# A change to a kernel

A Trainium2 kernel in Tile for eight cores. Each change is traced through the code before it is run; then its result is given, and at the end why.

## The inputs

From the reference program:

~~~python
D_MODEL = 1024
BATCH = 1
SEQ = 1024
DEPTH = 1
SB_HEADS = 8
SB_HEAD_DIM = 128
SB_WIDTH = SB_HEADS * SB_HEAD_DIM
SB_BLOCK = 128
GDN_HEADS = 8
GDN_HEAD_DIM = 128
GDN_WIDTH = GDN_HEADS * GDN_HEAD_DIM
GDN_CONV = 4
GDN_CHUNK = 64
PEER_HEADS = 8
PEER_N_KEYS = 128
PEER_N_EXPERTS = PEER_N_KEYS * PEER_N_KEYS
PEER_D_KEY = 256
PEER_HALF = PEER_D_KEY // 2
PEER_TOPK = 16
PEER_TOKEN_BLOCK = 128
IN_WIDTH = 3 * SB_WIDTH + 3 * GDN_WIDTH + GDN_WIDTH + 2 * GDN_HEADS + 2 * D_MODEL
EPS = 1e-6
kernel_name = "hybrid_stickbreak_gdn_peer_block"
_drawn_inputs = setup_float32
def setup_float32(seed: int = 0) -> dict:
    key = jax.random.key(0)
    ks = jax.random.split(key, 20)
    f32 = jnp.float32
    nrm = lambda k, shape, scale: jax.random.normal(k, shape, f32) * scale
    gain = lambda k, shape: 1.0 + 0.02 * jax.random.normal(k, shape, f32)
    dt = jnp.exp(jax.random.uniform(ks[7], (DEPTH, GDN_HEADS), f32, np.log(1e-3), np.log(1e-1)))
    return {
        "x": jax.random.normal(ks[0], (BATCH, SEQ, D_MODEL), f32),
        "mix_norm_w": gain(ks[1], (DEPTH, D_MODEL)),
        "w_in": nrm(ks[2], (DEPTH, D_MODEL, IN_WIDTH), D_MODEL ** -0.5),
        "sb_q_norm_w": gain(ks[3], (DEPTH, SB_HEAD_DIM)),
        "sb_k_norm_w": gain(ks[4], (DEPTH, SB_HEAD_DIM)),
        "gdn_conv_w": nrm(ks[5], (DEPTH, GDN_CONV, 3 * GDN_WIDTH), GDN_CONV ** -0.5),
        "gdn_a_log": jnp.log(jax.random.uniform(ks[6], (DEPTH, GDN_HEADS), f32, 1.0, 16.0)),
        "gdn_dt_bias": dt + jnp.log(-jnp.expm1(-dt)),
        "gdn_out_norm_w": gain(ks[8], (DEPTH, GDN_HEAD_DIM)),
        "w_branch_sb": nrm(ks[9], (DEPTH, SB_WIDTH, D_MODEL), SB_WIDTH ** -0.5),
        "w_branch_gdn": nrm(ks[10], (DEPTH, GDN_WIDTH, D_MODEL), GDN_WIDTH ** -0.5),
        "w_out": nrm(ks[11], (DEPTH, D_MODEL, D_MODEL), D_MODEL ** -0.5),
        "ffn_norm_w": gain(ks[12], (DEPTH, D_MODEL)),
        "peer_w_q": nrm(ks[13], (DEPTH, D_MODEL, PEER_HEADS * PEER_D_KEY), D_MODEL ** -0.5),
        "peer_keys1": nrm(ks[14], (DEPTH, PEER_HEADS, PEER_N_KEYS, PEER_HALF), PEER_HALF ** -0.5),
        "peer_keys2": nrm(ks[15], (DEPTH, PEER_HEADS, PEER_N_KEYS, PEER_HALF), PEER_HALF ** -0.5),
        "peer_u": nrm(ks[16], (DEPTH, PEER_N_EXPERTS, D_MODEL), D_MODEL ** -0.5),
        "peer_v": nrm(ks[17], (DEPTH, PEER_N_EXPERTS, D_MODEL), PEER_TOPK ** -0.5),
    }
def setup_float32(seed=0):
    import zlib
    import numpy as np
    out = dict(_drawn_inputs(seed))
    spreads = {}
    factors = {'mix_norm_w': 2.896,
     'sb_q_norm_w': 7.777,
     'sb_k_norm_w': 7.49,
     'gdn_out_norm_w': 4.96,
     'ffn_norm_w': 24.874}
    for name, (base, spread) in spreads.items():
        noise = np.random.default_rng([zlib.crc32(name.encode()), seed]).standard_normal(out[name].shape)
        drawn = base * np.exp(spread * noise) if base else spread * noise
        out[name] = __import__('jax').numpy.asarray(drawn.astype(out[name].dtype))
    for name, factor in factors.items():
        out[name] = (out[name] * factor).astype(out[name].dtype)
    return out
def setup_inputs():
    return {k: jnp.asarray(v).astype(jnp.bfloat16) for k, v in setup_float32(0).items()}
~~~

## The kernel

This version passes the check below. Parts that the changes do not touch are left out, as marked.

~~~python
import numpy as np
import ml_dtypes
import concourse.bass as bass
import concourse.tile as tile
from concourse import mybir
from contextlib import ExitStack
F32 = mybir.dt.float32
F32R = mybir.dt.float32r
BF = mybir.dt.bfloat16
I32 = mybir.dt.int32
U32 = mybir.dt.uint32
A = mybir.ActivationFunctionType
ALU = mybir.AluOpType
AX = mybir.AxisListType
ET = mybir.EngineType
S = 1024
D = 1024
P = 128
C = 128
NCH = 8
EPS = 1e-6
GROUPS = [list(range(8))]
HYPER = [(0, 1, 16), (1, 1, 8), (2, 1, 5), (3, 1, 4), (4, 1, 3), (5, 3, 2), (8, 8, 1)]
NCAND = 50
LNEXP = "natural_log_exp_and_others"
def input_shard_spec():
    ax = ("core_a", "core_b", "hbm")
    return {
        "gdn_a_log": (None, ax),
        "gdn_dt_bias": (None, ax),
        "peer_u": (None, ax, None),
        "peer_v": (None, ax, None),
    }
def _consts():
    j = np.arange(P)[:, None]
    i = np.arange(P)[None, :]
    out = [np.eye(P), (j == 0) * np.ones((P, P)), (j == 64) * np.ones((P, P)), (i >= j) * 1.0,
           np.where(j >= i, -1.0, 0.0), -np.ones((P, P)), (i > j) * 1.0, np.ones((P, P))]
    for lev in range(7):
        s = 1 << lev
        out.append(((i // (2 * s) == j // (2 * s)) & ((i // s) % 2 == 1) & ((j // s) % 2 == 0)) * 1.0)
    return np.stack(out, 1).astype(ml_dtypes.bfloat16)
class Region:
    def __init__(self, mem, lo, hi):
        self.mem, self.at, self.hi, self.rings = mem, lo * 1024, hi * 1024, {}
    def take(self, shape, dt):
        n = int(np.prod(shape[1:])) * (2 if dt == BF else 4)
        o = self.at
        self.at = (o + n + 31) // 32 * 32
        assert self.at <= self.hi, (self.at, self.hi)
        return o
    def tile(self, shape, dt, name, tag=None, ring=1):
        key = tag or name
        if key not in self.rings:
            self.rings[key] = [[self.take(shape, dt) for _ in range(ring)], 0]
        r = self.rings[key]
        o = r[0][r[1] % len(r[0])]
        r[1] += 1
        return self.mem.tile(shape, dt, name=name, tag=f"{name}_{o}", offset=o)
def kernel(tc, ins, outs, dbg=None):
# ... lines 61 to 63 left out
    def dump(name, ap):
        if dbg is not None and name in dbg:
            nc.gpsimd.dma_start(out=dbg[name][tuple(slice(None) for _ in ap.shape)], in_=ap)
    with ExitStack() as top:
        mem = top.enter_context(tc.sbuf_pool(name="mem", bufs=1))
        ps = top.enter_context(tc.psum_pool(name="ps", bufs=8))
        R = lambda lo, hi: Region(mem, lo, hi)
        def bank(dt=F32, n=512):
            return ps.tile([P, n], dt, name="bk", tag="bk")
        def exchange(dst, src, **kw):
            with tc.collective(replica_groups=GROUPS, shared_outs=[dst], sems=1) as cc:
                (sem,) = cc.sems
                inc = cc.remote_dma_broadcast_einops(dst, src, remote_sem=sem, **kw)
                cc.wait_inc(sem, 16, acquire=[dst])
        H = lambda hf: slice(hf * 512, hf * 512 + 512)
        ck = lambda ap: ap.rearrange("p (c t) -> p c t", t=C)
        top.enter_context(tc.manual_schedule(engines={ET.Activation, ET.SP, ET.PE, ET.DVE}))
        region_b = tc.manual_schedule(engines={ET.Pool})
        region_b.__enter__()
        P0, WD, PR = R(0, 14), R(14, 28), R(28, 62)
        XR = R(152, 198)
        WSC = R(126, 152)
        cst = nc.inline_tensor(_consts())
        cb = P0.tile([P, 15, P], BF, "cb")
        nc.sync.dma_start(out=cb[:, 0:1, :], in_=cst[:, 0:1, :])
        smr, smr2 = P0.tile([32, P], BF, "smr"), P0.tile([32, P], BF, "smr2")
        rows = lambda name: ins[name][0, :].rearrange("(k p) -> k p", p=P)
        ab16 = P0.tile([P, 8, 16], BF, "ab16")
        ad_r = P0.tile([P, 2], BF, "ad_r")
        xr = [XR.tile([P, D], BF, f"xr{t}") for t in range(8)]
        raws = {}
        order = [4096, 3072, 5120, 0, 1024, 2048, 6144]
        def load_w(off):
            raw = WSC.tile([P, 8, P], BF, "wraw", ring=3)
            nc.sync.dma_start(out=raw[:], in_=ins["w_in"][0, :, bass.ds(pid * P + off, P)].rearrange("(k p) c -> p k c", p=P))
            return raw
        ld_x = lambda eng, t: eng.dma_start(out=xr[t][:], in_=ins["x"][0, t * P:(t + 1) * P, :])
        ld_x(nc.scalar, 0)
        ld_x(nc.sync, 1)
# ... lines 103 to 113 left out
        for i, nm in enumerate(("gdn_a_log", "gdn_dt_bias")):
            nc.gpsimd.dma_start(out=ad_r[:, i:i + 1], in_=ins[nm][0:1, 0:1].to_broadcast([P, 1]), allow_slow_non_contiguous=True)
        for j in range(3):
            nc.gpsimd.dma_start(out=smr[8 + 4 * j:12 + 4 * j, :], in_=ins["gdn_conv_w"][0, :, bass.ds(pid * P + j * 1024, P)])
# ... lines 118 to 120 left out
        cf = P0.tile([P, 4, P], F32, "cf")
        selr = P0.tile([P, 2, P], F32R, "selr")
        onesr = P0.tile([P, P], F32R, "onesr")
        nonesr = P0.tile([P, P], F32R, "nonesr")
        idf, idb = cf[:, 0, :], cb[:, 0, :]
        nones, m_strict, onesb = cb[:, 5, :], cb[:, 6, :], cb[:, 7, :]
        lmask = lambda l: cb[:, 8 + l, :]
        eps = P0.tile([P, 1], F32, "eps")
        one = P0.tile([P, 1], F32, "one")
        nc.vector.memset(eps[:], EPS)
        nc.vector.memset(one[:], 1.0)
        nega = P0.tile([P, 1], F32, "nega")
        xoT = P0.tile([P, 8, P], BF, "xoT")
        sgT = WD.tile([P, 16, P], F32, "sgT")
        recvo = WD.tile([P, 8, P], BF, "recvo")
        recvg = WD.tile([P, 8, 2, P], BF, "recvg")
        qn = PR.tile([P, S], F32R, "qn")
        kn = PR.tile([P, S], F32R, "kn")
        vn = PR.tile([P, 8, P], BF, "vn")
        gqk = PR.tile([P, NCH, 2, C], F32R, "gqk")
        gv = PR.tile([P, S], F32R, "gv")
        zr = PR.tile([P, S], F32, "zr")
        gc = PR.tile([P, S], F32, "gc")
        beta = PR.tile([P, S], F32, "beta")
        nc.scalar.preload_act_table_set(LNEXP)
        XT = R(94, 126)
        xT = XT.tile([P, 8, S], F32R, "xT")
        LG = R(62, 94)
        MS = R(198, 206)
        ssq = P0.tile([P, 8], F32, "ssq")
        rs = P0.tile([P, 8], F32, "rs")
        rsb = MS.tile([P, S], F32, "rsb")
        nc.gpsimd.tensor_copy(cf[:, 0, :], idb)
        sm, sm2 = P0.tile([P, 8], F32, "sm"), P0.tile([P, 24], F32, "sm2")
        mw, cw = sm[:], sm2[:, 0:12].rearrange("p (j i) -> p j i", j=3)
        fw, qw, kw_, gow = sm2[:, 12:20], sm2[:, 20:21], sm2[:, 21:22], sm2[:, 22:23]
        ad = P0.tile([P, 2], F32, "ad")
        ab = P0.tile([P, 8, 2], BF, "ab")
        def load_x(t, on_act):
            b = bank(BF, 1024)
            for k in range(8):
                nc.tensor.transpose(b[:, k * P:(k + 1) * P], xr[t][:, k * P:(k + 1) * P], idb)
            (nc.scalar.copy if on_act else nc.vector.tensor_copy)(xT[:, :, t * P:(t + 1) * P], b[:].rearrange("p (k c) -> p k c", k=8))
        def sq_x(t):
            jk = WSC.tile([P, D], BF, "jk")
            nc.scalar.activation(out=jk[:], in_=xr[t][:], func=A.Square, accum_out=ssq[:, t:t + 1])
        def rs_of(hf):
            s4 = slice(hf * 4, hf * 4 + 4)
            nc.scalar.activation(out=rs[:, s4], in_=ssq[:, s4], func=A.Ln, scale=1.0 / D, bias=eps[:])
            nc.scalar.activation(out=rs[:, s4], in_=rs[:, s4], func=A.Exp, scale=-0.5)
        def rsb_of(hf):
            b = bank()
            for i in range(4):
                nc.tensor.matmul(b[:, i * P:(i + 1) * P], lhsT=rs[:, hf * 4 + i:hf * 4 + i + 1].to_broadcast([P, P]), rhs=idf, start=True, stop=True)
            nc.scalar.copy(rsb[:, H(hf)], b[:])
        def project(w, hf):
            b = bank()
            for k in range(8):
                nc.tensor.matmul(b[:], lhsT=w[:, k, :], rhs=xT[:, k, H(hf)], start=(k == 0), stop=(k == 7))
            return b
        def project_part(b, w, hf, ks):
            for k in ks:
                nc.tensor.matmul(b[:], lhsT=w[:, k, :], rhs=xT[:, k, H(hf)], start=(k == 0), stop=(k == 7))
        def conv_diag(j):
            dg = GP.tile([P, 4, P], F32R, "dg", ring=2)
            nc.gpsimd.tensor_tensor(out=dg[:], in0=idf.unsqueeze(1).to_broadcast([P, 4, P]), in1=cw[:, j, :].unsqueeze(2).to_broadcast([P, 4, P]), op=ALU.mult)
            return dg
        def scaled_w(off, pieces=1):
            raw = raws.pop(off)
            w = WSC.tile([P, 8, P], F32R, "wsc", ring=3)
            n = 8 // pieces
            for i in range(pieces):
                kk = slice(i * n, i * n + n)
                nc.gpsimd.tensor_tensor(out=w[:, kk], in0=raw[:, kk], in1=mw[:, kk].unsqueeze(2).to_broadcast([P, n, P]), op=ALU.mult)
            i = order.index(off) + 3
            if i < len(order):
                raws[order[i]] = load_w(order[i])
            return w
        GP = R(184, 198)
        HT = R(24, 28)
        ga = XR.tile([P, S], F32, "ga")
        ge = XR.tile([P, S], F32, "ge")
        G = XR.tile([P, S], F32R, "G")
        hTf = WSC.tile([P, 8, P], F32, "hTf")
        hTh = HT.tile([P, 8, P], BF, "hTh")
        ev = lambda dst, hf, b: nc.vector.tensor_tensor(out=dst, in0=b[:], in1=rsb[:, H(hf)], op=ALU.mult)
        def padded():
            gp = GP.tile([P, S + 4], F32R, "gp", ring=2)
            nc.gpsimd.memset(gp[:, 0:4].bitcast(F32), 0.0)
            return gp
        def ev_pad(gp, hf, b):
            ev(gp[:, 4 + hf * 512:4 + hf * 512 + 512], hf, b)
# ... lines 213 to 227 left out
        wab = WSC.tile([P, 8, P], F32R, "wsc", ring=3)
# ... lines 229 to 261 left out
        def conv(j, gp, dg, sl):
            for hf in range(2):
                b = bank()
                for i in range(4):
                    nc.tensor.matmul(b[:], lhsT=dg[:, i, :], rhs=gp[:, 1 + i + hf * 512:1 + i + hf * 512 + 512], start=(i == 0), stop=(i == 3))
                nc.scalar.activation(out=sl[:, H(hf)], in_=b[:], func=A.Silu)
        sl1, sl0 = LG.tile([P, S], F32, "sl1"), LG.tile([P, S], F32, "sl0")
# ... lines 269 to 281 left out
        rst = MS.tile([P, S], BF, "rst")
# ... lines 283 to 294 left out
        qraw, kraw = [LG.tile([P, S], F32, "qraw", ring=2) for _ in range(2)]
        vT = MS.tile([P, S], BF, "vT")
        def sb_ev(raw, w):
            for hf in range(2):
                ev(raw[:, H(hf)], hf, project(w, hf))
# ... lines 300 to 306 left out
        PB = R(152, 198)
        cols = PB.tile([P, 4, 8], F32, "cols")
        gb = PB.tile([16, C], F32, "gb")
# ... lines 310 to 314 left out
        def norm_sq(src, on_pool=False):
            sq = LG.tile([P, S], F32R, "sq", ring=2)
            if on_pool:
                nc.gpsimd.tensor_tensor(out=sq[:], in0=src, in1=src, op=ALU.mult)
            else:
                nc.scalar.activation(out=sq[:], in_=src, func=A.Square)
            return sq
        def norm(sq, src, dst, wcol, scale_in, view=lambda a: a):
            bs = [bank(), bank()]
            for hf in range(2):
                nc.tensor.matmul(bs[hf][:], lhsT=onesr[:], rhs=sq[:, H(hf)], start=True, stop=True)
            norm_tail(bs, src, dst, wcol, scale_in, view)
        def norm_r(bs, scale_in):
            r = norm_ln(bs, scale_in)
            nc.scalar.activation(out=r[:], in_=r[:], func=A.Exp, scale=-0.5)
            return r
        def norm_ln(bs, scale_in):
            r = LG.tile([P, S], F32, "rr", ring=2)
            for hf in range(2):
                nc.scalar.activation(out=r[:, H(hf)], in_=bs[hf][:], func=A.Ln, scale=scale_in, bias=eps[:])
            return r
        def norm_tail(bs, src, dst, wcol, scale_in, view=lambda a: a):
            r = norm_r(bs, scale_in)
            nc.vector.scalar_tensor_tensor(out=dst, in0=view(src), scalar=wcol, in1=view(r[:]), op0=ALU.mult, op1=ALU.mult)
        DT = PB.tile([P, 8, C], F32, "DT")
        egr = PB.tile([P, 8, C], F32, "egr")
        qe = PB.tile([P, 8, C], F32R, "qe")
# ... lines 342 to 345 left out
        nc.tensor.transpose(b[:, 0:16], gb[:], idf[0:16, 0:16])
        nc.vector.tensor_copy(cols[:, 0:2, :], b[:, 0:16].rearrange("p (a c) -> p a c", a=2))
        for c in range(8):
            nc.vector.tensor_scalar(out=DT[:, c, :], in0=gc[:, c * C:(c + 1) * C], scalar1=cols[:, 0, c:c + 1], scalar2=0.0, op0=ALU.subtract, op1=ALU.min)
        sb_ev(kraw, w_sbk)
        nc.vector.tensor_copy(xoT[:], xT[:, :, bass.ds(vpid * P, P)].bitcast(F32))
        nc.vector.tensor_tensor(out=hTf[:], in0=xoT[:], in1=rsb[:, bass.ds(vpid * P, P)].unsqueeze(1).to_broadcast([P, 8, P]), op=ALU.mult)
        norm(sq_k, sl1[:], gqk[:, :, 0, :], 1.0, 1.0, ck)
        w_sbv = scaled_w(order[5])
        nc.scalar.activation(out=DT[:], in_=DT[:], func=A.Exp)
        DTb = PB.tile([P, 8, C], F32, "DTb")
        nc.vector.tensor_tensor(out=DTb[:], in0=DT[:], in1=ck(beta[:]), op=ALU.mult)
        bs = [bank(), bank()]
        for hf in range(2):
            nc.tensor.matmul(bs[hf][:], lhsT=onesr[:], rhs=sq_q[:, H(hf)], start=True, stop=True)
        sq_q = norm_sq(qraw[:], True)
        wz = scaled_w(order[6])
        nc.gpsimd.tensor_tensor(out=hTh[:], in0=hTf[:], in1=mw.unsqueeze(2).to_broadcast([P, 8, P]), op=ALU.mult)
        nc.gpsimd.tensor_tensor(out=DT[:], in0=DT[:], in1=cf[:, 3, :].unsqueeze(1).to_broadcast([P, 8, C]), op=ALU.mult)
        bv0 = project(w_sbv, 0)
        bq = [bank(), bank()]
# ... lines 367 to 369 left out
        ev(vT[:, H(0)], 0, bv0)
        norm_tail(bs, sl0[:], gqk[:, :, 1, :], P ** -0.5, 1.0, ck)
        ev(vT[:, H(1)], 1, bv1)
        nc.scalar.activation(out=cols[:, 3, :], in_=cols[:, 0, :], func=A.Exp)
        nc.vector.tensor_tensor(out=cols[:, 2, :], in0=cols[:, 1, :], in1=cols[:, 3, :], op=ALU.mult)
        sq_k = norm_sq(kraw[:])
        qws = P0.tile([P, 1], F32, "qws")
        nc.vector.tensor_scalar(out=qws[:], in0=qw, scalar1=P ** -0.5, scalar2=kw_, op0=ALU.mult, op1=ALU.mult)
        att = PB.tile([P, 8, C], F32R, "att")
        nlt = PB.tile([P, 8, C], BF, "nlt")
        kbe = PB.tile([P, 8, P], F32R, "kbe")
        kwt = PB.tile([P, 8, P], F32R, "kwt")
        vb = PB.tile([P, 8, P], F32R, "vb")
        pair = {}
        def gdn_pair(c2):
            b = pair[c2] = bank()
            for i in range(2):
                c = c2 * 2 + i
                nc.tensor.matmul(b[:, i * 256:(i + 1) * 256], lhsT=gqk[:, c, 0, :], rhs=gqk[:, c, :, :], start=True, stop=True)
        def gdn_nlt(c2):
            cs = slice(c2 * 2, c2 * 2 + 2)
            bv = pair[c2][:].rearrange("p (c q t) -> p c q t", c=2, q=2)
            nc.vector.scalar_tensor_tensor(out=nlt[:, cs, :], in0=bv[:, :, 0, :], scalar=-1.0, in1=DTb[:, cs, :], op0=ALU.mult, op1=ALU.mult)
        def gdn_att(c2):
            cs = slice(c2 * 2, c2 * 2 + 2)
            bv = pair[c2][:].rearrange("p (c q t) -> p c q t", c=2, q=2)
            nc.vector.tensor_tensor(out=att[:, cs, :], in0=bv[:, :, 1, :], in1=DT[:, cs, :], op=ALU.mult)
        nat = {}
        def nat_mm(c2):
            b = nat[c2] = bank()
            for i in range(2):
                c = c2 * 2 + i
                nc.tensor.matmul(b[:, i * 256:i * 256 + P], lhsT=gqk[:, c, 0, :], rhs=idr, start=True, stop=True)
                nc.tensor.matmul(b[:, i * 256 + P:(i + 1) * 256], lhsT=gv[:, c * C:(c + 1) * C], rhs=idr, start=True, stop=True)
        def nat_scale(c2):
            kk = lambda i: nat[c2][:, i * 256:i * 256 + P]
            vv = lambda i: nat[c2][:, i * 256 + P:(i + 1) * 256]
            for i in range(2):
                c = c2 * 2 + i
                nc.vector.tensor_scalar(out=kbe[:, c, :], in0=kk(i), scalar1=cols[:, 2, c:c + 1], scalar2=None, op0=ALU.mult)
            for i in range(2):
                c = c2 * 2 + i
                nc.scalar.mul(out=kwt[:, c, :], in_=kk(i), mul=DT[:, c, C - 1:C])
                nc.scalar.mul(out=vb[:, c, :], in_=vv(i), mul=cols[:, 1, c:c + 1])
        PBS, MS2 = R(126, 152), R(198, 206)
        osb = PBS.tile([P, S], BF, "osb")
        geo = lambda c, j: (max(512 * c, P * j), 512 * (c + 1) - max(512 * c, P * j))
        sbs, zs_, obs, as_ = {}, {}, {}, {}
        def z_mm(c, j):
            t0, n = geo(c, j)
            z = zs_[c, j] = bank()
            nc.tensor.matmul(z[:, :n], lhsT=kn[:, j * P:(j + 1) * P], rhs=qn[:, t0:t0 + n], start=True, stop=True)
        def z_clip(c, j):
            t0, n = geo(c, j)
            zc = PBS.tile([P, 512], F32R, "zc", ring=4)
            nc.vector.tensor_scalar(out=zc[:, :n], in0=zs_[c, j][:, :n], scalar1=40.0, scalar2=None, op0=ALU.min)
            zs_[c, j] = zc
        def z_logs(c, j):
            t0, n = geo(c, j)
            zc = zs_[c, j]
            e = MS2.tile([P, 512], F32, "sbe", ring=2)
            sp = PBS.tile([P, 512], F32R, "sp", ring=4)
            nc.scalar.activation(out=e[:, :n], in_=zc[:, :n].bitcast(F32), func=A.Exp)
            nc.scalar.activation(out=sp[:, :n], in_=e[:, :n], func=A.Ln, bias=one[:])
            sp = sp[:, :n]
            if t0 == P * j:
                nc.gpsimd.tensor_tensor(out=sp[:, :P], in0=sp[:, :P].bitcast(F32), in1=m_strict, op=ALU.mult)
            sbs[c, j] = (sp, zc[:, :n])
            if j:
                tl = tails[c, j - 1] = PBS.tile([P, 512], F32R, "tl", ring=4)
                if j == 4 * c + 3:
                    nc.gpsimd.tensor_copy(tl[:, :n], sp.bitcast(F32))
                else:
                    nn = geo(c, j + 1)[1]
                    nc.gpsimd.tensor_tensor(out=tl[:, n - nn:n], in0=sp[:, n - nn:n].bitcast(F32), in1=tails[c, j][:, :nn].bitcast(F32), op=ALU.add)
                    if nn < n:
                        nc.gpsimd.tensor_copy(tl[:, :n - nn], sp[:, :n - nn].bitcast(F32))
        tails = {}
        idr, ntri = selr[:, 0, :], selr[:, 1, :]
        nc.vector.tensor_copy(idr, idb)
        nc.vector.tensor_copy(ntri, cb[:, 4, :])
        def p_sum(c, j):
# ... lines 452 to 454 left out
            pb = bank()
            nc.tensor.matmul(pb[:, :n], lhsT=idr, rhs=zc, start=True, stop=False)
            nc.tensor.matmul(pb[:, :n], lhsT=ntri, rhs=sp, start=False, stop=(j == nj - 1))
            if j < nj - 1:
                tt, nn = geo(c, j + 1)
                nc.tensor.matmul(pb[:, tt - t0:n], lhsT=nonesr[:], rhs=tails[c, j][:, :nn], start=False, stop=True)
            a = as_[c, j] = MS2.tile([P, 512], BF, "sba", ring=3)
            nc.scalar.activation(out=a[:, :n], in_=pb[:, :n], func=A.Exp)
            if t0 == P * j:
                nc.gpsimd.tensor_tensor(out=a[:, :P], in0=a[:, :P], in1=m_strict, op=ALU.mult)
        def p_out(c, j):
            nj = 4 * c + 4
            if j == nj - 1:
                obs[c] = bank()
            t0, n = geo(c, j)
            nc.tensor.matmul(obs[c][:, t0 - 512 * c:], lhsT=vn[:, j, :], rhs=as_[c, j][:, :n], start=(j == nj - 1), stop=(j == 0), skip_group_check=True)
            if j == 0:
                (nc.scalar.copy if c else nc.vector.tensor_copy)(osb[:, H(c)], obs[c][:])
        elast = PB.tile([P, 8, 1], F32, "elast")
        tps, ttps, Ts, TTs, nls = {}, {}, {}, {}, {}
        flat = lambda t: t[:].rearrange("p c t -> p (c t)")
        def masked(g, l, eng):
            nls[g, l] = nl = PB.tile([P, 4, C], BF, f"nl{g}", ring=2)
            eng.tensor_tensor(out=nl[:], in0=nlt[:, g * 4:g * 4 + 4, :], in1=lmask(l).unsqueeze(1).to_broadcast([P, 4, C]), op=ALU.mult)
        def solve_init(g):
            masked(g, 0, nc.vector)
            TTs[g] = PB.tile([P, 4, C], BF, f"TT{g}")
            nc.vector.tensor_tensor(out=TTs[g][:], in0=nls[g, 0][:], in1=idb.unsqueeze(1).to_broadcast([P, 4, C]), op=ALU.add)
            tps[g], ttps[g] = bank(), bank()
            for i in range(4):
                nc.tensor.matmul(tps[g][:, i * C:(i + 1) * C], lhsT=TTs[g][:, i, :], rhs=idb, start=(i == 0), stop=True, skip_group_check=True)
            nc.tensor.matmul(ttps[g][:], lhsT=idb, rhs=flat(TTs[g]), start=True, stop=True, skip_group_check=True)
            Ts[g] = PB.tile([P, 4, C], BF, f"T{g}")
            nc.scalar.copy(flat(Ts[g]), tps[g][:])
        WGS = [R(62, 70), R(78, 86), R(70, 78)]
        wgs = []
        def load_gates():
            n = len(wgs)
            if n < 4:
                wg = WGS[n % 3].tile([P, 8, 512], BF, "wg")
                nc.sync.dma_start(out=wg[:], in_=ins["w_in"][0, :, 7184 + n * 512:7184 + (n + 1) * 512].rearrange("(k p) c -> p k c", p=P))
                wgs.append(wg)
        for n in range(2):
            load_gates()
        U = R(94, 126)
        uTs = [U.tile([P, 8, 1024], BF, "uT0")]
        UR, UR2, UR3 = R(110, 126), R(38, 46), R(198, 206)
        urs = []
        def u_load(ring):
            j = len(urs)
            if j < 16:
                ur = (UR if j < 8 else UR2 if j < 12 else UR3).tile([P, D], BF, "ur", ring=ring)
                nc.sync.dma_start(out=ur[:], in_=ins["peer_u"][0, j * P:(j + 1) * P, :])
                urs.append(ur)
        for _ in range(8):
            u_load(8)
        load_gates()
        u_done = [0]
        def u_steps(m, eng=None):
            for j in range(u_done[0], u_done[0] + m):
                b = bank(BF, 1024)
                for k in range(8):
                    nc.tensor.transpose(b[:, k * P:(k + 1) * P], urs[j][:, k * P:(k + 1) * P], idb)
                dst, src = uTs[j // 8][:, :, (j % 8) * P:(j % 8 + 1) * P], b[:].rearrange("p (k e) -> p k e", k=8)
                if eng == "both":
                    nc.scalar.copy(dst[:, 0:4], src[:, 0:4])
                    nc.vector.tensor_copy(dst[:, 4:8], src[:, 4:8])
                elif eng == "act" or (eng is None and j % 2):
                    nc.scalar.copy(dst, src)
                else:
                    nc.vector.tensor_copy(dst, src)
            u_done[0] += m
        gate_mm = [(n, i, k) for n in range(4) for i in range(4) for k in range(8)]
        gbk = {}
        def gate_sigmoid(n):
            g_ = sgT[:, n * 4:n * 4 + 4, :]
            nc.vector.tensor_scalar(out=g_, in0=g_, scalar1=1e18, scalar2=None, op0=ALU.min)
            nc.scalar.activation(out=g_, in_=g_, func=A.Ln, bias=one[:])
            nc.scalar.activation(out=g_, in_=g_, func=A.Exp, scale=-1.0)
        def gates(m):
            for _ in range(min(m, len(gate_mm))):
                n, i, k = gate_mm.pop(0)
                if (i, k) == (0, 0):
                    gbk[n] = bank()
                nc.tensor.matmul(gbk[n][:, i * P:(i + 1) * P], lhsT=wgs[n][:, k, i * P:(i + 1) * P], rhs=hTh[:, k, :], start=(k == 0), stop=(k == 7))
                if (i, k) == (3, 7):
                    load_gates()
                    nc.scalar.activation(out=sgT[:, n * 4:n * 4 + 4, :].rearrange("p a t -> p (a t)"), in_=gbk[n][:], func=A.Exp, scale=-1.0)
# ... lines 543 to 552 left out
        solve_init(1)
        gdn_att(0)
        gdn_att(1)
        for g in range(2):
            masked(g, 1, nc.vector)
        zl = [(c, j) for c in range(2) for j in reversed(range(4 * c + 4))]
        sums, outs_ = list(zl), list(zl)
        def do_sum():
            if sums:
                p_sum(*sums.pop(0))
        def do_out():
            if len(outs_) > len(sums) + (1 if sums else 0):
                p_out(*outs_.pop(0))
        for l in range(1, 7):
            Aa = {}
            for g in range(2):
                ap_ = bank()
                for i in range(4):
                    nc.tensor.matmul(ap_[:, i * C:(i + 1) * C], lhsT=nls[g, l][:, i, :], rhs=Ts[g][:, i, :], start=(i == 0), stop=True, skip_group_check=True)
                Aa[g] = PB.tile([P, 4, C], BF, f"Aa{g}")
                nc.vector.tensor_copy(flat(Aa[g]), ap_[:])
            if l == 1:
                gdn_att(2)
                gdn_att(3)
            if l < 6:
                for g in range(2):
                    masked(g, l + 1, nc.vector)
            if l == 1:
                bz = bank()
                project_part(bz, wz, 1, range(0, 4))
            else:
                gates(8)
            for g in range(2):
                for i in range(4):
                    nc.tensor.matmul(ttps[g][:, i * C:(i + 1) * C], lhsT=Aa[g][:, i, :], rhs=TTs[g][:, i, :], start=False, stop=True, skip_group_check=True)
                if l < 6:
                    for i in range(4):
                        nc.tensor.matmul(tps[g][:, i * C:(i + 1) * C], lhsT=TTs[g][:, i, :], rhs=Aa[g][:, i, :], start=False, stop=True, skip_group_check=True)
                    Ts[g] = PB.tile([P, 4, C], BF, f"T{g}")
                    nc.scalar.copy(flat(Ts[g]), tps[g][:])
                    TTs[g] = PB.tile([P, 4, C], BF, f"TT{g}")
                    (nc.scalar.copy if g else nc.vector.tensor_copy)(flat(TTs[g]), ttps[g][:])
            if 1 < l < 6:
                nat_scale(l - 2)
            if l < 5:
                nat_mm(l - 1)
            if l > 4:
                for k in zl[2 * l - 10:2 * l - 8]:
                    z_mm(*k)
                    z_clip(*k)
                    z_logs(*k)
            if l == 1:
                project_part(bz, wz, 1, range(4, 8))
                ev(zr[:, H(1)], 1, bz)
# ... lines 607 to 611 left out
                nc.gpsimd.tensor_scalar(out=qn[:], in0=qn[:].bitcast(F32), scalar1=qws[:], scalar2=None, op0=ALU.mult)
            else:
                gates(8)
            if l == 2:
                nc.scalar.activation(out=r_k[:], in_=r_k[:], func=A.Exp, scale=-0.5)
                nc.gpsimd.tensor_tensor(out=kn[:], in0=kraw[:], in1=r_k[:], op=ALU.mult)
            if l == 3:
                nc.scalar.activation(out=egr[:], in_=ck(gc[:]), func=A.Exp)
                nc.gpsimd.tensor_tensor(out=qe[:], in0=gqk[:, :, 1, :].bitcast(F32), in1=egr[:], op=ALU.mult)
            if l == 4:
                nc.vector.tensor_copy(elast[:], egr[:, :, C - 1:C])
                b = bank(BF, 1024)
                for j in range(8):
                    nc.tensor.transpose(b[:, j * P:(j + 1) * P], vT[:, j * P:(j + 1) * P], idb)
                nc.vector.tensor_copy(vn[:], b[:].rearrange("p (j d) -> p j d", j=8))
        WBR = R(62, 94)
        wb = []
        def load_branches():
            for nm in ("w_branch_sb", "w_branch_gdn"):
                wb.append(WBR.tile([P, 8, D], BF, nm))
                wload(nc.sync, wb[-1][:], nm)
        wload = lambda eng, dst, name: eng.dma_start(out=dst, in_=ins[name][0].rearrange("(k p) c -> p k c", p=P))
        zs1 = [k for k in zl if k[0]]
        def do_z():
            if zs1:
                k = zs1.pop(0)
                z_mm(*k)
                z_clip(*k)
                z_logs(*k)
        for _ in range(4):
            u_load(4)
        WOA, WOR = R(188, 196), R(126, 146)
        wo_ = [WOA.tile([P, 4, D], BF, "woa")]
        w_o = ins["w_out"][0].rearrange("(k p) c -> p k c", p=P)
        nc.sync.dma_start(out=wo_[0][:], in_=w_o[:, 0:4])
        TTf = PB.tile([P, 8, C], F32R, "TTf", tag="DTb")
        nkc = PB.tile([P, 8, C], F32R, "nkc", tag="egr")
        for g in range(2):
            cs = slice(g * 4, g * 4 + 4)
            nc.vector.tensor_copy(TTf[:, cs, :].rearrange("p c t -> p (c t)"), ttps[g][:])
        do_sum()
        do_z()
        do_sum()
        do_z()
        for g in range(2):
            cs = slice(g * 4, g * 4 + 4)
            b = bank()
            for i in range(4):
                c = g * 4 + i
                nc.tensor.matmul(b[:, i * C:(i + 1) * C], lhsT=kbe[:, c, :], rhs=TTf[:, c, :], start=True, stop=True)
            nc.scalar.mul(out=nkc[:, cs, :].rearrange("p c t -> p (c t)"), in_=b[:], mul=-1.0)
        oT = PB.tile([P, S], F32, "oT", tag="DT")
        sq = PR.tile([P, S], F32R, "sqo", tag="gc")
        r = PR.tile([P, S], F32, "ro", tag="beta")
        og = PB.tile([P, 2, S], BF, "og", tag="kbe")
        su = PR.tile([P, S], F32, "su", tag="gv")
        def z_silu(hf):
            nc.vector.tensor_scalar(out=su[:, H(hf)], in0=zr[:, H(hf)], scalar1=-1.0, scalar2=40.0, op0=ALU.mult, op1=ALU.min)
            nc.scalar.activation(out=su[:, H(hf)], in_=su[:, H(hf)], func=A.Exp)
            nc.scalar.activation(out=su[:, H(hf)], in_=su[:, H(hf)], func=A.Ln, bias=one[:])
        def gdn_sq(h):
            nc.scalar.activation(out=sq[:, h], in_=oT[:, h], func=A.Square)
        def gdn_var(h):
            n = h.stop - h.start
            b = bank()
            nc.tensor.matmul(b[:, :n], lhsT=onesr[:], rhs=sq[:, h], start=True, stop=True)
            nc.scalar.activation(out=r[:, h], in_=b[:, :n], func=A.Ln, scale=1.0 / P, bias=eps[:])
        def gdn_scale(h):
            nc.vector.scalar_tensor_tensor(out=r[:, h], in0=r[:, h], scalar=-0.5, in1=su[:, h], op0=ALU.mult, op1=ALU.subtract)
            nc.scalar.activation(out=r[:, h], in_=r[:, h], func=A.Exp)
        def gdn_prod(h):
            nc.vector.tensor_tensor(out=r[:, h], in0=r[:, h], in1=zr[:, h], op=ALU.mult)
            nc.vector.scalar_tensor_tensor(out=oT[:, h], in0=oT[:, h], scalar=gow, in1=r[:, h], op0=ALU.mult, op1=ALU.mult)
        def gdn_split(h):
            nc.scalar.copy(og[:, 0, h], oT[:, h])
            nc.vector.tensor_tensor(out=og[:, 1, h], in0=oT[:, h], in1=og[:, 0, h], op=ALU.subtract)
        st = None
        s1, s2, s3 = slice(0, 512), slice(512, 768), slice(768, 1024)
        for c in range(8):
            vbk = bank()
            nc.tensor.matmul(vbk[:, :P], lhsT=TTf[:, c, :], rhs=vb[:, c, :], start=True, stop=(c == 0))
            do_out()
            if c:
                nc.tensor.matmul(vbk[:, :P], lhsT=nkc[:, c, :], rhs=st[:], start=False, stop=True)
            if c == 7:
                gdn_var(s2)
            gates(6)
            vnew = PB.tile([P, P], F32R, "vnew", ring=2)
# ... lines 700 to 703 left out
            if c:
                nc.tensor.matmul(ob[:, :C], lhsT=st[:], rhs=qe[:, c, :], start=True, stop=False)
            do_sum()
            if c < 7:
                sb_ = bank()
                nc.tensor.matmul(sb_[:, :P], lhsT=kwt[:, c, :], rhs=vnew[:], start=True, stop=True)
                st2 = MS2.tile([P, P], F32R, "st2", ring=2)
                if c:
                    nc.vector.scalar_tensor_tensor(out=st2[:], in0=st[:].bitcast(F32), scalar=elast[:, c, :], in1=sb_[:, :P], op0=ALU.mult, op1=ALU.add)
                else:
                    nc.vector.tensor_copy(st2[:], sb_[:, :P])
            nc.tensor.matmul(ob[:, :C], lhsT=vnew[:], rhs=att[:, c, :], start=(c == 0), stop=True)
# ... lines 716 to 747 left out
        gdn_prod(s2)
        gdn_split(slice(0, 768))
        gdn_prod(s3)
        gdn_split(s3)
# ... lines 752 to 754 left out
        uTs.append(U.tile([P, 8, 1024], BF, "uT1"))
# ... lines 756 to 762 left out
        wo_.append(WOR.tile([P, 4, D], BF, "wob"))
        gate_dma = WOR.tile([1, 16], BF, "gate_dma")
        nc.sync.dma_start(out=gate_dma[:], in_=recvg[0:1, 0, 0, 0:16])
        nc.sync.dma_start(out=wo_[1][:], in_=w_o[:, 4:8])
        keysT = WOR.tile([P, 8, 2, P], BF, "keysT")
        KR = R(146, 150)
        krs = []
        for nm in ("peer_keys1", "peer_keys2"):
            kr = KR.tile([P, 8, P], BF, "kr", ring=2)
            nc.sync.dma_start(out=kr[:], in_=ins[nm][0].rearrange("h n d -> n h d"))
            krs.append(kr)
        WQ = R(152, 184)
        wqs = [WQ.tile([P, 8, 512], BF, f"wq{q4}") for q4 in range(4)]
        for q4 in range(2):
            nc.sync.dma_start(out=wqs[q4][:], in_=ins["peer_w_q"][0][:, q4 * 512:(q4 + 1) * 512].rearrange("(k p) c -> p k c", p=P))
        HA = R(28, 44)
        hall = HA.tile([P, 2, 8, 8, 64], BF, "hall")
        PD1, PD2 = R(46, 62), R(184, 198)
        mT = PD1.tile([P, 8, P], F32, "mT")
        mh = PD1.tile([P, 8, P], BF, "mh")
        ml = PD1.tile([P, 8, P], BF, "ml")
        x2T = R(22, 26).tile([P, 8, P], F32, "x2T")
        u_steps(2)
        for src, w, parts in ((0, wb[0], 1), (1, wb[1], 2)):
# ... lines 787 to 790 left out
            for g in range(2):
# ... lines 792 to 802 left out
                else:
                    t_ = PD1.tile([P, 4, P], F32, "mt", tag=f"mt{g}")
# ... lines 805 to 810 left out
        sq2 = PD2.tile([P, 8, P], BF, "sq2")
# ... lines 812 to 825 left out
        rs2 = PD2.tile([P, P], F32, "rs2")
        nc.scalar.activation(out=rs2[:], in_=b[:, :P], func=A.Ln, scale=1.0 / D, bias=eps[:])
        nc.scalar.activation(out=rs2[:], in_=rs2[:], func=A.Exp, scale=-0.5)
        x2w = PD1.tile([P, 8, P], F32, "x2w", tag="mT")
        hh = PD1.tile([P, 2, 8, 64], BF, "hh")
# ... lines 831 to 842 left out
        SC = R(14, 22).tile([P, 16, P], F32, "SC")
        qq = []
        def score(g):
            b2 = bank()
            for i in range(4):
                row = g * 4 + i
                for a in range(2):
                    nc.tensor.matmul(b2[:, i * P:(i + 1) * P], lhsT=qq[g][a][:, i * P:(i + 1) * P], rhs=keysT[:, row // 2, row % 2, :], start=(a == 0), stop=(a == 1))
            nc.scalar.copy(SC[:, g * 4:g * 4 + 4, :].rearrange("p a n -> p (a n)"), b2[:])
        for g in range(4):
# ... lines 853 to 856 left out
            qh = PD2.tile([P, 512], BF, "qh", ring=2)
            ql = PD2.tile([P, 512], BF, "ql", ring=2)
# ... lines 859 to 866 left out
        GAR = R(62, 94)
        GA = GAR.tile([P, 16, 2, 8, 64], BF, "GA")
        def act_tile(f, j):
            b = bank()
            for k in range(8):
                nc.tensor.matmul(b[:], lhsT=uTs[j // 8][:, k, (j % 8) * P:(j % 8 + 1) * P], rhs=hall[:, f, :, k, :], start=(k == 0), stop=(k == 7))
            nc.scalar.activation(out=GA[:, j, f].rearrange("p r t -> p (r t)"), in_=b[:], func=A.Gelu)
# ... lines 874 to 877 left out
        TK = R(126, 142)
        v16 = TK.tile([P, 16, 16], F32, "v16")
        i16 = TK.tile([P, 16, 16], U32, "i16")
        for row in range(16):
            s2 = TK.tile([P, P], F32, "s2", ring=2)
# ... lines 883 to 887 left out
        idx = TK.tile([P, 8, 2, 16], F32, "idx")
        nc.vector.tensor_copy(idx[:].rearrange("p h s i -> p (h s) i"), i16[:])
        nc.vector.tensor_scalar(out=idx[:, :, 0, :], in0=idx[:, :, 0, :], scalar1=128.0, scalar2=None, op0=ALU.mult)
        vv = v16[:].rearrange("p (h s) i -> p h s i", s=2)
        cand = TK.tile([P, 8, NCAND], F32, "cand")
        pay = TK.tile([P, 8, NCAND], F32, "pay")
# ... lines 894 to 900 left out
        topv = TK.tile([P, 8, 16], F32, "topv")
        for h in range(8):
            c2 = TK.tile([P, NCAND], F32, "c2", ring=2)
# ... lines 904 to 907 left out
        sel = TK.tile([P, 8, NCAND], F32, "sel")
        nc.vector.tensor_tensor(out=sel[:], in0=cand[:], in1=bc(topv[:, :, 15:16]), op=ALU.is_ge)
        gt = TK.tile([P, 8, NCAND], F32, "gt")
# ... lines 911 to 913 left out
        zs = TK.tile([P, 8], F32, "zs")
# ... lines 915 to 917 left out
        gi = TK.tile([P, 8, NCAND], I32, "gi")
        nc.vector.tensor_scalar(out=gi[:], in0=gt[:], scalar1=float(2 ** 20 - 1), scalar2=None, op0=ALU.mult)
        g1 = TK.tile([P, 8, NCAND], I32, "g1")
        g0 = TK.tile([P, 8, NCAND], I32, "g0")
        nc.vector.tensor_scalar(out=g1[:], in0=gi[:], scalar1=10, scalar2=None, op0=ALU.logical_shift_right)
        nc.vector.tensor_scalar(out=g0[:], in0=gi[:], scalar1=1023, scalar2=None, op0=ALU.bitwise_and)
        SG = R(14, 22)
        ex = SG.tile([P, 2, 8, 16], F32, "ex")
        for f, g_ in ((0, g1), (1, g0)):
            key = TK.tile([P, 8, NCAND], F32, "key", tag=("gt", "gi")[f])
            nc.vector.scalar_tensor_tensor(out=key[:], in0=pay[:], scalar=1024.0, in1=g_[:], op0=ALU.mult, op1=ALU.add)
            nc.vector.scalar_tensor_tensor(out=key[:], in0=key[:], scalar=1.0, in1=sel[:], op0=ALU.add, op1=ALU.mult)
            for h in range(8):
                c2 = TK.tile([P, NCAND], F32, "c2", ring=2)
# ... lines 932 to 934 left out
        exi = SG.tile([P, 2, P], I32, "exi")
        nc.vector.tensor_scalar(out=exi[:], in0=ex[:].rearrange("p f h k -> p f (h k)"), scalar1=-1.0, scalar2=None, op0=ALU.add)
        ti = SG.tile([P, 4, P], I32, "ti")
# ... lines 938 to 940 left out
        tf = SG.tile([P, 3, P], F32, "tf")
# ... lines 942 to 947 left out
        eT = SG.tile([P, 3, P], BF, "eT")
# ... lines 949 to 954 left out
        for j in range(16):
            vj = (V1 if j < 9 else V2).tile([P, D], BF, f"v{j}")
            nc.sync.dma_start(out=vj[:], in_=ins["peer_v"][0, j * P:(j + 1) * P, :])
            vt.append(vj)
        IO = R(146, 150)
        iot = IO.tile([P, P, 16], BF, "iot")
        nc.gpsimd.iota(iot[:], pattern=[[1, P], [0, 16]], base=0, channel_multiplier=0, allow_small_or_imprecise_dtypes=True)
        OHR = R(126, 142)
        WSR = R(198, 206)
        WRR = R(152, 184)
        wr = [WRR.tile([P, 8, 16, 32], BF, f"wr{q}") for q in range(4)]
        FR, PRR, FO = R(94, 104), R(36, 46), R(28, 36)
        FIN = (R(110, 126), R(126, 142))
        rest = list(acts[NA2:])
        def onehots(u):
            tq = slice(u * 16, u * 16 + 16)
            oh = [OHR.tile([P, P, 16], BF, f"oh{e}", ring=2) for e in range(2)]
            for e in range(2):
                nc.vector.tensor_tensor(out=oh[e][:], in0=iot[:], in1=eT[:, e, tq].unsqueeze(1).to_broadcast([P, P, 16]), op=ALU.is_equal)
            nc.vector.tensor_tensor(out=oh[0][:], in0=oh[0][:], in1=eT[:, 2, tq].unsqueeze(1).to_broadcast([P, P, 16]), op=ALU.mult)
            return oh
        def scatter(u, oh, ws):
            for t4 in range(4):
                b = bank()
                for i in range(4):
                    t = t4 * 4 + i
                    nc.tensor.matmul(b[:, i * P:(i + 1) * P], lhsT=oh[1][:, :, t], rhs=oh[0][:, :, t], start=True, stop=True)
                o = (u % 2) * 16 + t4 * 4
                nc.scalar.copy(ws[:, :, o:o + 4], b[:].rearrange("p (t e) -> p e t", t=4))
        def weigh(q):
            f, t0 = q // 2, (q % 2) * 32
            for j in range(16):
                g_ = GA[:, j, f, :, t0:t0 + 32]
                nc.vector.tensor_tensor(out=g_, in0=g_, in1=wr[q][:, :, j, :], op=ALU.mult)
        def scatter_half(u, ws, fill):
            oh = onehots(u)
            fill()
            scatter(u, oh, ws)
            if u % 2:
                q = u // 2
                exchange(wr[q][:], ws[:], rearrange="R p (S j) t -> S p R j t")
        def partial(part, d2, q, k0):
            f, t0 = q // 2, (q % 2) * 32
            b = bank()
            for dd in range(2):
                d = d2 * 2 + dd
                for j in range(16):
                    nc.tensor.matmul(b[:, dd * 256:(dd + 1) * 256], lhsT=vt[j][:, d * P:(d + 1) * P], rhs=GA[:, j, f, :, t0:t0 + 32], start=(j == 0), stop=(j == 15))
            nc.scalar.copy(part[:, d2 * 2 - k0:d2 * 2 + 2 - k0, :].rearrange("p a t -> p (a t)"), b[:])
        def send(part, nk):
            prec = PRR.tile([P, 8, nk, 32], BF, "prec", ring=2)
            exchange(prec[:], part[:], rearrange="R p k (S t) -> S p R k t")
            return prec
        def finish(prec, q, k0, nk):
# ... lines 1009 to 1012 left out
            fo = FO.tile([P, nk, 32], BF, "fo", ring=2)
# ... lines 1014 to 1017 left out
            ft = FO.tile([32, nk * P], BF, "ft", ring=2)
# ... lines 1019 to 1021 left out
            fin = FIN[(q + k0 // 4) % 2].tile([32, 8, nk * P], BF, "fin")
            exchange(fin[:], ft[:], repeat="R p d -> S p R d")
            nc.sync.dma_start(out=out[0].rearrange("(r q i) d -> q i r d", q=4, i=32)[q][:, :, k0 * P:(k0 + nk) * P], in_=fin[:])
        def some_acts():
            for _ in range(2):
                act_tile(*rest.pop(0))
        for q in range(2):
            ws = WSR.tile([P, P, 32], BF, "ws")
# ... lines 1030 to 1034 left out
        for q in range(3):
            part = FR.tile([P, 8, 256], BF, "part", ring=2)
            if q < 2:
                ws = WSR.tile([P, P, 32], BF, "ws")
# ... lines 1039 to 1047 left out
        half = [FR.tile([P, 4, 256], BF, "part", ring=2) for _ in range(2)]
# ... lines 1049 to 1057 left out
~~~

## The check

Each version is built for the chip and then run in the instruction-level simulator with its race detector on. The run must end, and the outputs must be finite and agree with the reference within bounds. A version can fail by a data race, a semaphore race, a deadlock, NaN or inf, wrong values, a read of memory that it has not written, or a refusal by the build. The simulator fills memory that was never written with NaN and refuses most reads of bytes that still belong to an earlier tile. Tile gives a tile its slot at its first write; tiles of one tag take their slots in the order in which the code first writes them, while other ready work may be reordered; a deadlock over slots is found when the kernel is built. The race detector takes semaphore waits and drains, with what follows from them, as order. Queue order serves between TensorE's matmuls and transposes, except in the row-tile case below; on another engine it does not order a compute instruction's write after an earlier compute instruction's read, whatever the distance. It also counts as data races, when nothing orders them, two engines on one PSUM bank and 32-partition quadrant, reads included; two matmuls from different row tiles of one tiling mode into one bank and quadrant; and two Pool instructions in which different Q7 cores both read or both write the same 16 partitions, the cores being counted from each operand's start partition. A wait on an engine's compute instruction covers its earlier compute instructions. Most reads of SBUF or PSUM bytes last written under another tensor's name are refused, padding included.

## Change 1, to the kernel above

~~~diff
--- before.py
+++ after.py
@@ -38,7 +38,8 @@
            np.where(j >= i, -1.0, 0.0), -np.ones((P, P)), (i > j) * 1.0, np.ones((P, P))]
     for lev in range(7):
         s = 1 << lev
-        out.append(((i // (2 * s) == j // (2 * s)) & ((i // s) % 2 == 1) & ((j // s) % 2 == 0)) * 1.0)
+        m = ((i // (2 * s) == j // (2 * s)) & ((i // s) % 2 == 1) & ((j // s) % 2 == 0)) * 1.0
+        out.append(m.T if lev else m)
     return np.stack(out, 1).astype(ml_dtypes.bfloat16)
 class Region:
     def __init__(self, mem, lo, hi):
@@ -410,7 +411,7 @@
             for i in range(2):
                 c = c2 * 2 + i
                 nc.scalar.mul(out=kwt[:, c, :], in_=kk(i), mul=DT[:, c, C - 1:C])
-                nc.scalar.mul(out=vb[:, c, :], in_=vv(i), mul=cols[:, 1, c:c + 1])
+                nc.vector.tensor_scalar(out=vb[:, c, :], in0=vv(i), scalar1=cols[:, 1, c:c + 1], scalar2=None, op0=ALU.mult)
         PBS, MS2 = R(126, 152), R(198, 206)
         osb = PBS.tile([P, S], BF, "osb")
         geo = lambda c, j: (max(512 * c, P * j), 512 * (c + 1) - max(512 * c, P * j))
@@ -471,15 +472,13 @@
             if j == 0:
                 (nc.scalar.copy if c else nc.vector.tensor_copy)(osb[:, H(c)], obs[c][:])
         elast = PB.tile([P, 8, 1], F32, "elast")
-        tps, ttps, Ts, TTs, nls = {}, {}, {}, {}, {}
+        tps, ttps, Ts, TTs = {}, {}, {}, {}
         flat = lambda t: t[:].rearrange("p c t -> p (c t)")
-        def masked(g, l, eng):
-            nls[g, l] = nl = PB.tile([P, 4, C], BF, f"nl{g}", ring=2)
-            eng.tensor_tensor(out=nl[:], in0=nlt[:, g * 4:g * 4 + 4, :], in1=lmask(l).unsqueeze(1).to_broadcast([P, 4, C]), op=ALU.mult)
         def solve_init(g):
-            masked(g, 0, nc.vector)
-            TTs[g] = PB.tile([P, 4, C], BF, f"TT{g}")
-            nc.vector.tensor_tensor(out=TTs[g][:], in0=nls[g, 0][:], in1=idb.unsqueeze(1).to_broadcast([P, 4, C]), op=ALU.add)
+            nl0 = PB.tile([P, 4, C], BF, f"nl{g}")
+            nc.vector.tensor_tensor(out=nl0[:], in0=nlt[:, g * 4:g * 4 + 4, :], in1=lmask(0).unsqueeze(1).to_broadcast([P, 4, C]), op=ALU.mult)
+            TTs[g] = PB.tile([P, 4, C], BF, f"TT{g}", ring=2)
+            nc.vector.tensor_tensor(out=TTs[g][:], in0=nl0[:], in1=idb.unsqueeze(1).to_broadcast([P, 4, C]), op=ALU.add)
             tps[g], ttps[g] = bank(), bank()
             for i in range(4):
                 nc.tensor.matmul(tps[g][:, i * C:(i + 1) * C], lhsT=TTs[g][:, i, :], rhs=idb, start=(i == 0), stop=True, skip_group_check=True)
@@ -553,8 +552,6 @@
         solve_init(1)
         gdn_att(0)
         gdn_att(1)
-        for g in range(2):
-            masked(g, 1, nc.vector)
         zl = [(c, j) for c in range(2) for j in reversed(range(4 * c + 4))]
         sums, outs_ = list(zl), list(zl)
         def do_sum():
@@ -564,42 +561,54 @@
             if len(outs_) > len(sums) + (1 if sums else 0):
                 p_out(*outs_.pop(0))
         for l in range(1, 7):
+            if l == 6:
+                TTf = PB.tile([P, 8, C], F32R, "TTf", tag="DTb")
+                nkc = PB.tile([P, 8, C], F32R, "nkc", tag="egr")
             Aa = {}
             for g in range(2):
                 ap_ = bank()
                 for i in range(4):
-                    nc.tensor.matmul(ap_[:, i * C:(i + 1) * C], lhsT=nls[g, l][:, i, :], rhs=Ts[g][:, i, :], start=(i == 0), stop=True, skip_group_check=True)
+                    nc.tensor.matmul(ap_[:, i * C:(i + 1) * C], lhsT=nlt[:, g * 4 + i, :], rhs=Ts[g][:, i, :], start=(i == 0), stop=True, skip_group_check=True)
                 Aa[g] = PB.tile([P, 4, C], BF, f"Aa{g}")
-                nc.vector.tensor_copy(flat(Aa[g]), ap_[:])
-            if l == 1:
-                gdn_att(2)
-                gdn_att(3)
-            if l < 6:
-                for g in range(2):
-                    masked(g, l + 1, nc.vector)
+                nc.vector.tensor_tensor(out=Aa[g][:], in0=ck(ap_[:]), in1=lmask(l).unsqueeze(1).to_broadcast([P, 4, C]), op=ALU.mult)
             if l == 1:
                 bz = bank()
                 project_part(bz, wz, 1, range(0, 4))
             else:
                 gates(8)
             for g in range(2):
-                for i in range(4):
-                    nc.tensor.matmul(ttps[g][:, i * C:(i + 1) * C], lhsT=Aa[g][:, i, :], rhs=TTs[g][:, i, :], start=False, stop=True, skip_group_check=True)
                 if l < 6:
                     for i in range(4):
                         nc.tensor.matmul(tps[g][:, i * C:(i + 1) * C], lhsT=TTs[g][:, i, :], rhs=Aa[g][:, i, :], start=False, stop=True, skip_group_check=True)
                     Ts[g] = PB.tile([P, 4, C], BF, f"T{g}")
                     nc.scalar.copy(flat(Ts[g]), tps[g][:])
-                    TTs[g] = PB.tile([P, 4, C], BF, f"TT{g}")
+                for i in range(4):
+                    nc.tensor.matmul(ttps[g][:, i * C:(i + 1) * C], lhsT=Aa[g][:, i, :], rhs=TTs[g][:, i, :], start=False, stop=True, skip_group_check=True)
+                if l < 6:
+                    TTs[g] = PB.tile([P, 4, C], BF, f"TT{g}", ring=2)
                     (nc.scalar.copy if g else nc.vector.tensor_copy)(flat(TTs[g]), ttps[g][:])
-            if 1 < l < 6:
-                nat_scale(l - 2)
             if l < 5:
                 nat_mm(l - 1)
+                nat_scale(l - 1)
+            if l in (2, 3):
+                gdn_att(l)
             if l > 4:
-                for k in zl[2 * l - 10:2 * l - 8]:
+                zz = zl[2 * l - 10:2 * l - 8]
+                for k in zz:
                     z_mm(*k)
+                if l == 6:
+                    for g in range(2):
+                        nc.vector.tensor_copy(TTf[:, g * 4:g * 4 + 4, :].rearrange("p c t -> p (c t)"), ttps[g][:])
+                for k in zz:
                     z_clip(*k)
+                if l == 6:
+                    for g in range(2):
+                        b = bank()
+                        for i in range(4):
+                            c = g * 4 + i
+                            nc.tensor.matmul(b[:, i * C:(i + 1) * C], lhsT=kbe[:, c, :], rhs=TTf[:, c, :], start=True, stop=True)
+                        nc.scalar.mul(out=nkc[:, g * 4:g * 4 + 4, :].rearrange("p c t -> p (c t)"), in_=b[:], mul=-1.0)
+                for k in zz:
                     z_logs(*k)
             if l == 1:
                 project_part(bz, wz, 1, range(4, 8))
@@ -644,22 +653,10 @@
         wo_ = [WOA.tile([P, 4, D], BF, "woa")]
         w_o = ins["w_out"][0].rearrange("(k p) c -> p k c", p=P)
         nc.sync.dma_start(out=wo_[0][:], in_=w_o[:, 0:4])
-        TTf = PB.tile([P, 8, C], F32R, "TTf", tag="DTb")
-        nkc = PB.tile([P, 8, C], F32R, "nkc", tag="egr")
-        for g in range(2):
-            cs = slice(g * 4, g * 4 + 4)
-            nc.vector.tensor_copy(TTf[:, cs, :].rearrange("p c t -> p (c t)"), ttps[g][:])
         do_sum()
         do_z()
         do_sum()
         do_z()
-        for g in range(2):
-            cs = slice(g * 4, g * 4 + 4)
-            b = bank()
-            for i in range(4):
-                c = g * 4 + i
-                nc.tensor.matmul(b[:, i * C:(i + 1) * C], lhsT=kbe[:, c, :], rhs=TTf[:, c, :], start=True, stop=True)
-            nc.scalar.mul(out=nkc[:, cs, :].rearrange("p c t -> p (c t)"), in_=b[:], mul=-1.0)
         oT = PB.tile([P, S], F32, "oT", tag="DT")
         sq = PR.tile([P, S], F32R, "sqo", tag="gc")
         r = PR.tile([P, S], F32, "ro", tag="beta")
~~~

### Trace

**1. Hunks.**
(a) `_consts`: level masks 1 to 6 are transposed; cb slots 9 to 14 change, slot 8 stays.
(b) `nat_scale`: `vb` moves from ACT to DVE.
(c) `masked` and `nls` go; `nl{g}` becomes ring 1, `TT{g}` becomes ring 2.
(d) The `masked(g, 1)` calls go.
(e) Solve loop: `lhsT` is unmasked `nlt`, and the mask is applied while evacuating `ap_`. tps is updated before ttps. `nat_scale(l - 1)` runs in its own trip. `gdn_att(2)` and `gdn_att(3)` move to trips 2 and 3. The z work is split into three loops. TTf and nkc are built inside trip 6.
(f) The old TTf/nkc block goes.

**2. Mask algebra.** Is (N∘M)T equal to (NT)∘M?
`nlt[k, i]` holds N[i,k], so `lhsT=nlt, rhs=Ts` gives (NT)[i,j] = Σk N[i,k]T[k,j], partition i, free j. Entering level l, T is block diagonal with blocks of s = 2^l. At l=1, T came from `nl0` plus identity, so blocks of 2. For (i,j) in the level mask, only k in j's s-block contributes, and each such (i,k) is in the mask too. The two forms agree.
Orientation: the old mask has partition j in an even half and free i in an odd half. Aa has i on partitions, so it needs partition odd, free even: `m.T`. Level 0 still multiplies `nlt` directly and keeps `m`. Indices `8 + l` run to 14 of 15. At l=6, s=64: rows 64–127, columns 0–63, as required.

**3. Unmasked half of `nlt`.** DTb is formed from DT before Pool multiplies DT by `cf[:, 3, :]`, so `nlt` has a diagonal and a wrong-side half. Can it leak? Those entries meet T[k,j] = 0 outside blocks, or land where the mask is zero. NaN would leak, but DT is `exp(min(.,0))`, at most 1, times beta and normalised products, hence finite. T's zeros are exact: the PSUM sums add masked products. The bf16 rounding point of Aa is unchanged, since a 0/1 mask is exact. Values stay.

**4. New operands.** `ck(ap_[:])` splits 512 into [P, 4, 128], matching the broadcast mask and Aa. One input is PSUM fp32, the other SBUF bf16, the output SBUF bf16. The Trainium skill's PSUM page allows a VectorE instruction one PSUM tensor input, and this has one. `vb` on DVE has the exact form of the `kbe` line, with `cols[:, 1]` as per-partition pointer scalar. Legal.

**5. The update order.** Does the swap read a new TT or T too early?
Trip 1, g=0: tps += TTᵀ·Aa with old TT; Ts copied by ACT; ttps += Aaᵀ·TT still with old `TTs[g]`, as the rebinding follows. Middle trip 3 is the same. Trip 6 skips tps and adds only ttps. ACT's read of the tps bank and PE's write of the ttps bank are on distinct banks. Ts is ring 1, and its previous readers are the `ap_` matmuls earlier in the trip. Ring 2 for TT alternates offsets, and each offset's old readers are a trip back. Flags: `start` only on the first writes, the rest accumulate, as before.

**6. Space.** Per g, nl drops from 2 KiB to 1 and TT grows from 1 to 2 KiB, each tile 4·128·2 bytes. The PB total is the same to the byte.

**7. PSUM slots.** Do the pair banks, now held longer, exceed eight?
Start of trip 1: tps0, tps1, ttps0, ttps1, pair2, pair3 = 6. `ap_` for g=0 makes 7 and Aa frees it; g=1 likewise. `bz` makes 7 and stays until `ev(zr[:, H(1)], ...)`. `nat_mm(0)` makes 8, exactly full; `nat_scale(0)` directly after frees one. `bz` then drains, leaving 6.
Could a gate bank be open as well? gate_mm has 128 entries. Printed calls are 10 of 8 in trips 2 to 6 and 8 of 6, together 128, so none is needed before trip 2.
Trip 2: 6, `ap_` 7, gbk[0] 7, `nat_mm(1)` 8, freed by its scale; `gdn_att(2)` leaves 6. Trip 3: `ap_` 7, nat 7, `gdn_att(3)` and the finished gate bank leave 4. Trip 4: at most 6. Trip 5: 4 + gbk[1] + two z = 7. Trip 6: tps is no longer read; two ttps, gbk[2] and two z make 5; the nkc banks fit.
Lines 543–552 and 607–611 are left out. The old trip 1 needed a bank for `ap_` beside the same six, so at most one unseen bank can be open at that `ap_`. One held through to `nat_mm(0)` would make nine. This is the narrow place, and nothing printed shows such a bank.

**8. Queue cycles.** PE, ACT, DVE and SP follow code order, and every freeing read above precedes the allocation needing it in code. No wait points forward.

**9. Bank collisions in `nat_scale`.** The nat bank is read by DVE (kbe0, kbe1), ACT (kwt0), DVE (vb0), ACT (kwt1), DVE (vb1). Reads of two engines on one bank count as a race if unordered. Tile serializes same-bank pairs of two engines within a tensor, and the generated waits alternate in code order. It costs time only. The pair banks are read by DVE alone.

**10. Moved reads of DT, att, vb.** `gdn_att` at trips 2 and 3 reads DT after Pool's mask multiply. DT's bytes go to oT only after the loop. `att`, `kwt` and `vb` are first read in the chunk loop. `cols[:, 2]` is written before the solve. The calls cover c2 = 0..3 for nat_scale, and 2, 3 for att. Nothing is skipped.

**11. TTf, nkc earlier.** TTf takes DTb's offset, whose readers are the `nlt` products, before the solve. nkc takes egr's: read by `qe` in trip 3 and by the `elast` copy in trip 4. Writes come in trip 6, after both. `ttps[g]` is complete: both g's matmuls precede the copy. kbe is full after trip 4; og reuses its bytes later.

**12. z loops.** Trip 5 takes (0,3),(0,2); trip 6 (0,1),(0,0). All clips precede logs, so `zs_` is the SBUF tile when `z_logs` reads it. Four zc tiles fit ring 4 with no reuse before `do_sum`. tails[0,2] is written by (0,3) before (0,2) reads it. The split is sound.

**13. Removed names.** `masked` and `nls` served levels 0 to 6, all at printed sites now replaced. Tile derived the removed instructions' waits from data, and the new ones get their own.

**14. Weighing.** No fault found. The riskiest new access is `nat_mm(0)` in trip 1, taking the eighth bank while pair2 and pair3 are held; the adjacent `nat_scale(l - 1)`, with Aa's earlier evacuation of `ap_`, closes it. The remaining doubt is a bank opened in left-out lines, which would show as a deadlock. The forecast is a pass.

Verdict before the run: it passes the check (chance of passing: 83 in 100).

### Result

The version passed the check.

## Why change 1 passed

A near version deadlocked:

~~~text
concourse.bass_interp.DeadlockException: Deadlock detected!
Tile w_branch_sb_1432 (needed by I-1433, InstDMACopy from kernel.py::642) is waiting for a slot of tag 'w_branch_sb_63488' of pool 'mem' (bufs=1); live tiles on the bytes of that tag's free slots: wg_650, wg_913.
Tile vnew_1210 (needed by I-1211, InstTensorCopy from kernel.py::697) is waiting for a slot of tag 'vnew_199328' of pool 'mem' (bufs=1); live tiles on the bytes of that tag's free slots: woa_1157.
If tiles on the same bytes must be live at the same time, give one of them other bytes, for example with offset= or a larger ring window.
[cut]
~~~

From that version to this one:

~~~diff
--- before.py
+++ after.py
@@ -478,5 +478,5 @@
             nl0 = PB.tile([P, 4, C], BF, f"nl{g}")
             nc.vector.tensor_tensor(out=nl0[:], in0=nlt[:, g * 4:g * 4 + 4, :], in1=lmask(0).unsqueeze(1).to_broadcast([P, 4, C]), op=ALU.mult)
-            TTs[g] = PB.tile([P, 4, C], BF, f"TT{g}")
+            TTs[g] = PB.tile([P, 4, C], BF, f"TT{g}", ring=2)
             nc.vector.tensor_tensor(out=TTs[g][:], in0=nl0[:], in1=idb.unsqueeze(1).to_broadcast([P, 4, C]), op=ALU.add)
             tps[g], ttps[g] = bank(), bank()
@@ -586,5 +586,5 @@
                     nc.tensor.matmul(ttps[g][:, i * C:(i + 1) * C], lhsT=Aa[g][:, i, :], rhs=TTs[g][:, i, :], start=False, stop=True, skip_group_check=True)
                 if l < 6:
-                    TTs[g] = PB.tile([P, 4, C], BF, f"TT{g}")
+                    TTs[g] = PB.tile([P, 4, C], BF, f"TT{g}", ring=2)
                     (nc.scalar.copy if g else nc.vector.tensor_copy)(flat(TTs[g]), ttps[g][:])
             if l < 5:
~~~

The narrow place is the address of `vnew`, set by a running sum. `Region.tile` hands out PB bytes in the order of first calls. `elast` ends at 191136 (the region starts at 155648; the sum reproduces the address in the message). Then come per g `nl`, `TT`, `T`, and two `Aa`, each 1024 bytes a slot.

With `ring=2` in `solve_init`, TT takes 2048 bytes per g, so `vnew` starts at 201376. `WOA = R(188, 196)` ends at 200704. The two `vnew` slots end at 202400, 352 bytes under PB's limit of 202752. The kernel before the change had the same sum: `nl` ring 2, TT ring 1.

In the near version TT had one slot, so `vnew` moved down 2048 bytes to 199328, the address in the message, inside `woa`. The code fills `woa` before the chunk loop for the later output projection. `vnew` then waits for `woa` to be released, which lies beyond the chunk loop that needs `vnew`. The `w_branch_sb` wait on the `wg` tiles is likely the same stall: later `gates(6)` matmuls sit behind `vnew` on PE. The rule is the code's: the first call fixes the ring, so the `ring=2` in the loop adds nothing.

On a chip. No chip run of this version is shown, and a pass in the simulator leaves that open.

The trace in hindsight. The forecast was right. Step 6 holds the deciding fact, "The PB total is the same to the byte", and its 2 to 1 and 1 to 2 KiB recount correctly. It used the sum only for space, not to place `vnew` against `woa`; step 14 put the risk at `nat_mm(0)` instead. Step 8 never tested `woa` and would have cleared the near version too.

Steps 2, 3 and 5 recount: mask orientation, zero blocks and accumulation order hold. So does step 7: 80 + 48 = 128 gate matmuls and eight banks at `nat_mm(0)`. Its doubt about left-out lines 543–552 and 607–611, and step 13's claim on `masked`, rested on unseen code; the pass settles both for this build.

To carry over. When an edit changes a ring count or drops a tile in a bump-allocated region, recompute the address of every tile first taken after it and compare each with other regions on the same bytes, checking whether the overlapped tile must stay live past the new one's use. An unchanged sum of the bytes taken before a tile keeps its address.
